# Start-up rework: warm-up matmuls, bias-vector products packed into two PSUM banks, gain loads moved to the GpSimd queue, and input transposes interleaved with them

A Trainium2 kernel in raw Bass, reviewed for correctness before it was run.

## The reference

~~~python
import math
import jax, jax.numpy as jnp
from jax import lax
import numpy as np
D_MODEL = 1024
BATCH = 1
SEQ = 512
DEPTH = 1
HEAD_DIM = 64
ATTN_GROUPS = ((128, 1), (512, 4), (2048, 16))
HEADS_PER_GROUP = 4
N_ATTN_HEADS = HEADS_PER_GROUP * len(ATTN_GROUPS)
ATTN_WIDTH = N_ATTN_HEADS * HEAD_DIM
ATTN_OUT_WIDTH = HEADS_PER_GROUP * HEAD_DIM
CONV_WIDTH = D_MODEL
CONV_K = 3
N_BUCKETS = 32
MAX_DISTANCE = 2048
N_EXPERTS = 32
TOP_K = 4
D_EXPERT = D_MODEL
SWIGLU_LIMIT = 7.0
SWIGLU_ALPHA = 1.702
MOE_BLOCK = 128
EPS = 1e-6
IN_SPLITS = (CONV_WIDTH, CONV_WIDTH, CONV_WIDTH, ATTN_WIDTH, ATTN_WIDTH, ATTN_WIDTH, D_MODEL, D_MODEL)
IN_WIDTH = sum(IN_SPLITS)
IN_CUTS = tuple(int(c) for c in np.cumsum(IN_SPLITS)[:-1])
kernel_name = "hybrid_gated_conv_dilated_attn_moe"
def rms_norm(x, g):
    xf = x.astype(jnp.float32)
    y = xf * lax.rsqrt(jnp.mean(xf * xf, axis=-1, keepdims=True) + EPS)
    return (y * g.astype(jnp.float32)).astype(x.dtype)
def t5_causal_bucket(dist):
    max_exact = N_BUCKETS // 2
    d = jnp.maximum(dist.astype(jnp.float32), 1.0)
    large = max_exact + (jnp.log(d / max_exact) / math.log(MAX_DISTANCE / max_exact)
                         * (N_BUCKETS - max_exact)).astype(jnp.int32)
    large = jnp.minimum(large, N_BUCKETS - 1)
    return jnp.where(dist < max_exact, dist, large)
def dilated_window_attention(q, k, v, rel_bias_g, window, dil):
    B, S, H, Dh = q.shape
    blk = window // dil
    L = -(-S // (dil * blk)) * blk
    pad = L * dil - S
    nblk = L // blk
    def to_blocks(t):
        t = jnp.pad(t, ((0, 0), (0, pad), (0, 0), (0, 0))).reshape(B, L, dil, H, Dh)
        return t.transpose(0, 2, 3, 1, 4).reshape(B, dil, H, nblk, blk, Dh)
    def with_prev(t):
        prev = jnp.pad(t, ((0, 0), (0, 0), (0, 0), (1, 0), (0, 0), (0, 0)))[:, :, :, :-1]
        return jnp.concatenate([prev, t], axis=4)
    qb = to_blocks(q)
    kw = with_prev(to_blocks(k))
    vw = with_prev(to_blocks(v))
    qi = jnp.arange(blk)[:, None]
    kj = jnp.arange(2 * blk)[None, :]
    delta = qi + blk - kj
    band = (delta >= 0) & (delta <= blk)
    valid = band[None] & ((jnp.arange(nblk)[:, None, None] > 0) | (kj[None] >= blk))
    bucket = t5_causal_bucket(jnp.clip(delta, 0, blk) * dil)
    bias = rel_bias_g[bucket].transpose(2, 0, 1).astype(jnp.float32)
    logits = jnp.einsum('brhnqd,brhnkd->brhnqk', qb, kw,
                        preferred_element_type=jnp.float32) * (Dh ** -0.5)
    logits = logits + bias[:, None]
    logits = jnp.where(valid, logits, -jnp.inf)
    m = jnp.max(logits, axis=-1, keepdims=True)
    p = jnp.exp(logits - m)
    s = jnp.sum(p, axis=-1, keepdims=True)
    o = jnp.einsum('brhnqk,brhnkd->brhnqd', p, vw.astype(jnp.float32)) / s
    lse = (m + jnp.log(s))[..., 0]
    o = o.reshape(B, dil, H, L, Dh).transpose(0, 3, 1, 2, 4).reshape(B, L * dil, H, Dh)[:, :S]
    lse = lse.reshape(B, dil, H, L).transpose(0, 3, 1, 2).reshape(B, L * dil, H)[:, :S]
    return o, lse
def token_mixer(h, w_in, q_norm_g, k_norm_g, rel_bias, conv_w, w_branch_conv, w_branch_attn, w_out):
    B, S, _ = h.shape
    proj = h @ w_in
    c_b, c_c, c_x, q, k, v, g_conv, g_attn = jnp.split(proj, IN_CUTS, axis=-1)
    u = c_c * c_x
    u = lax.conv_general_dilated(u, conv_w.reshape(CONV_K, 1, CONV_WIDTH).astype(u.dtype),
                                 window_strides=(1,), padding=[(CONV_K - 1, 0)],
                                 dimension_numbers=('NWC', 'WIO', 'NWC'),
                                 feature_group_count=CONV_WIDTH)
    y_conv = (c_b * u) @ w_branch_conv
    q = rms_norm(q.reshape(B, S, N_ATTN_HEADS, HEAD_DIM), q_norm_g)
    k = rms_norm(k.reshape(B, S, N_ATTN_HEADS, HEAD_DIM), k_norm_g)
    v = v.reshape(B, S, N_ATTN_HEADS, HEAD_DIM)
    outs, lses = [], []
    for gi, (window, dil) in enumerate(ATTN_GROUPS):
        hs = slice(gi * HEADS_PER_GROUP, (gi + 1) * HEADS_PER_GROUP)
        o_g, lse_g = dilated_window_attention(q[:, :, hs], k[:, :, hs], v[:, :, hs],
                                              rel_bias[:, hs], window, dil)
        outs.append(o_g)
        lses.append(lse_g)
    outs = jnp.stack(outs, axis=0)
    wts = jax.nn.softmax(jnp.stack(lses, axis=0), axis=0)
    o = jnp.sum(wts[..., None] * outs, axis=0).astype(h.dtype)
    y_attn = o.reshape(B, S, ATTN_OUT_WIDTH) @ w_branch_attn
    merged = jax.nn.sigmoid(g_conv) * y_conv + jax.nn.sigmoid(g_attn) * y_attn
    return merged @ w_out
def moe(h, w_router, b_router, w_gate_up, b_gate_up, w_down, b_down):
    B, S, D = h.shape
    T = B * S
    TK = T * TOP_K
    hf = h.reshape(T, D)
    logits = (hf @ w_router + b_router).astype(jnp.float32)
    top_vals, top_idx = lax.top_k(logits, TOP_K)
    gates = jax.nn.softmax(top_vals, axis=-1).astype(h.dtype)
    flat_e = top_idx.reshape(-1)
    flat_tok = jnp.arange(TK, dtype=jnp.int32) // TOP_K
    order = jnp.argsort(flat_e, stable=True)
    sorted_e = flat_e[order]
    sorted_tok = flat_tok[order]
    sorted_w = gates.reshape(-1)[order]
    counts = jax.ops.segment_sum(jnp.ones((TK,), jnp.int32), flat_e, num_segments=N_EXPERTS)
    start = jnp.cumsum(counts) - counts
    pcounts = (counts + MOE_BLOCK - 1) // MOE_BLOCK * MOE_BLOCK
    pend = jnp.cumsum(pcounts)
    poff = pend - pcounts
    dest = poff[sorted_e] + (jnp.arange(TK, dtype=jnp.int32) - start[sorted_e])
    p_max = TK + N_EXPERTS * MOE_BLOCK
    n_blocks = p_max // MOE_BLOCK
    row_tok = jnp.full((p_max,), T, jnp.int32).at[dest].set(sorted_tok)
    hp = jnp.concatenate([hf, jnp.zeros((1, D), hf.dtype)], axis=0)
    xs = hp[row_tok].reshape(n_blocks, MOE_BLOCK, D)
    block_e = jnp.clip(jnp.searchsorted(pend, jnp.arange(n_blocks) * MOE_BLOCK, side='right'),
                       0, N_EXPERTS - 1)
    def expert_block(args):
        xb, e = args
        gu = xb @ w_gate_up[e] + b_gate_up[e]
        gate, up = gu[:, :D_EXPERT], gu[:, D_EXPERT:]
        gate = jnp.minimum(gate, SWIGLU_LIMIT)
        up = jnp.clip(up, -SWIGLU_LIMIT, SWIGLU_LIMIT)
        act = (up + 1) * (gate * jax.nn.sigmoid(SWIGLU_ALPHA * gate))
        return act @ w_down[e] + b_down[e]
    ys = lax.map(expert_block, (xs, block_e)).reshape(p_max, D)
    y_assign = ys[dest] * sorted_w[:, None]
    out = jax.ops.segment_sum(y_assign, sorted_tok, num_segments=T)
    return out.reshape(B, S, D)
def setup_inputs(seed: int = 0) -> dict:
    key = jax.random.key(seed)
    ks = jax.random.split(key, 20)
    f32 = jnp.float32
    nrm = lambda k, shape, scale: jax.random.normal(k, shape, f32) * scale
    return {
        "x": nrm(ks[0], (BATCH, SEQ, D_MODEL), 1.0),
        "norm1_g": 1.0 + nrm(ks[1], (DEPTH, D_MODEL), 0.01),
        "w_in": nrm(ks[2], (DEPTH, D_MODEL, IN_WIDTH), D_MODEL ** -0.5),
        "q_norm_g": 1.0 + nrm(ks[3], (DEPTH, HEAD_DIM), 0.01),
        "k_norm_g": 1.0 + nrm(ks[4], (DEPTH, HEAD_DIM), 0.01),
        "rel_bias": nrm(ks[5], (N_BUCKETS, N_ATTN_HEADS), 0.1),
        "conv_w": nrm(ks[6], (DEPTH, CONV_K, CONV_WIDTH), CONV_K ** -0.5),
        "w_branch_conv": nrm(ks[7], (DEPTH, CONV_WIDTH, D_MODEL), CONV_WIDTH ** -0.5),
        "w_branch_attn": nrm(ks[8], (DEPTH, ATTN_OUT_WIDTH, D_MODEL), ATTN_OUT_WIDTH ** -0.5),
        "w_out": nrm(ks[9], (DEPTH, D_MODEL, D_MODEL), D_MODEL ** -0.5),
        "norm2_g": 1.0 + nrm(ks[10], (DEPTH, D_MODEL), 0.01),
        "w_router": nrm(ks[11], (DEPTH, D_MODEL, N_EXPERTS), D_MODEL ** -0.5),
        "b_router": nrm(ks[12], (DEPTH, N_EXPERTS), 0.01),
        "w_gate_up": nrm(ks[13], (DEPTH, N_EXPERTS, D_MODEL, 2 * D_EXPERT), D_MODEL ** -0.5),
        "b_gate_up": nrm(ks[14], (DEPTH, N_EXPERTS, 2 * D_EXPERT), 0.01),
        "w_down": nrm(ks[15], (DEPTH, N_EXPERTS, D_EXPERT, D_MODEL), D_EXPERT ** -0.5),
        "b_down": nrm(ks[16], (DEPTH, N_EXPERTS, D_MODEL), 0.01),
    }
def reference(x, norm1_g, w_in, q_norm_g, k_norm_g, rel_bias, conv_w, w_branch_conv,
              w_branch_attn, w_out, norm2_g, w_router, b_router, w_gate_up, b_gate_up,
              w_down, b_down):
    for l in range(DEPTH):
        h = rms_norm(x, norm1_g[l])
        x = x + token_mixer(h, w_in[l], q_norm_g[l], k_norm_g[l], rel_bias, conv_w[l],
                            w_branch_conv[l], w_branch_attn[l], w_out[l])
        h = rms_norm(x, norm2_g[l])
        x = x + moe(h, w_router[l], b_router[l], w_gate_up[l], b_gate_up[l],
                    w_down[l], b_down[l])
    return x
_drawn_inputs = setup_inputs
def setup_inputs(seed=0):
    import zlib
    import numpy as np
    out = dict(_drawn_inputs(seed))
    spreads = {}
    factors = {'q_norm_g': 6.342, 'k_norm_g': 8.0, 'rel_bias': 2.986, 'b_gate_up': 8.0, 'b_down': 8.0}
    for name, (base, spread) in spreads.items():
        noise = np.random.default_rng([zlib.crc32(name.encode()), seed]).standard_normal(out[name].shape)
        drawn = base * np.exp(spread * noise) if base else spread * noise
        out[name] = __import__('jax').numpy.asarray(drawn.astype(out[name].dtype))
    for name, factor in factors.items():
        out[name] = (out[name] * factor).astype(out[name].dtype)
    return out
~~~

## The kernel before

This version passed the check below.

Parts that the change does not touch are left out, as marked.

~~~python
import math
from contextlib import ExitStack
import numpy as np
import concourse.bass as bass
from concourse import mybir
F32 = mybir.dt.float32
F32R = mybir.dt.float32r
BF16 = mybir.dt.bfloat16
U32 = mybir.dt.uint32
ALU = mybir.AluOpType
ACT = mybir.ActivationFunctionType
AX = mybir.AxisListType
P = 128
D = 1024
S = 512
NB = S // P
KD = D // P
DH = 64
HPG = 4
NG = 3
NH = HPG * NG
QT = NH * DH // P
AW = NH * DH
NE = 32
TOPK = 4
LIMIT = 7.0
ALPHA = 1.702
EPS = 1e-6
BUCKETS = 32
WINDOWS = ((128, 1), (512, 4), (2048, 16))
MAXDIST = 2048
NEG = -1e30
NSH = 2 * NB - 1
VEC = 2 * P
MAXOVER = S * TOPK // (P + 1)
MAXBLK = NE + MAXOVER
NCOL = MAXBLK + 1
OUT_OF_RANGE = 1 << 14
RAW = 3
UN = 4
XRAW, XUN = 6, 8
CH = 2048
UH = CH // 2
AHEAD = 3
C_ID, C_TRI, C_BLK, C_ONE, C_IOTA = 0, 128, 256, 384, 512
C_TOK, C_RMOD, C_SPARE, C_REC = 640, 648, 649, 650
NREC = NB * TOPK
C_END = C_REC + NREC
FILL = 11
EARLY = 3
BUSY = 14
NUP, NDOWN = 4, 2
OVER_STEPS = 4
def constants():
    c = np.zeros((P, C_END), np.float32)
    p = np.arange(P)
    c[:, C_ID:C_ID + P] = np.eye(P)
    c[:, C_TRI:C_TRI + P] = p[:, None] < p[None, :]
    c[:, C_BLK:C_BLK + P] = (p[:, None] // DH == p[None, :] // DH) / DH
    c[:, C_ONE:C_ONE + P] = 1.0
    c[:, C_IOTA:C_IOTA + P] = p[None, :] + 1
    for b in range(NB):
        token = NB * p + b
        c[:, C_TOK + 2 * b] = token // 256 * 256 - OUT_OF_RANGE
        c[:, C_TOK + 2 * b + 1] = token % 256
        for k in range(TOPK):
            c[:, C_REC + TOPK * b + k] = NB * p + b
# ... lines 68 to 76 left out
def bucket_rows():
    n = np.arange(VEC) - (P - 1)
    rows = np.zeros((BUCKETS + 1, NSH + 2, VEC), np.float32)
    for v in range(NSH + 2):
        g = max(0, v - NSH + 1)
        window, dil = WINDOWS[g]
        dist = -NB * n + (NB - 1 - v if g == 0 else 0)
        ok = (dist >= 0) & (dist <= window) & (dist % dil == 0)
        rows[bucket(np.maximum(dist, 0)), v, np.arange(VEC)] = ok
        rows[BUCKETS, v] = np.where(ok, 0.0, NEG)
    return rows.reshape(BUCKETS + 1, -1)
def weight_chunks():
    order = [("q", i) for i in range(3)] + [("k", i) for i in range(3)] + [("v", i) for i in range(3)]
# ... lines 90 to 97 left out
CHUNKS = weight_chunks()
NF = len(CHUNKS)
UF = 2 * NF
CPE = 12
UPE = 2 * CPE
GBANK = (0, 1, 2, 3, 0, 1, 3, 0)
PAIRS = HPG // 2 * NB
IN_COL = {"cb": 0, "cc": D, "cx": 2 * D, "q": 3 * D, "k": 3 * D + AW, "v": 3 * D + 2 * AW,
# ... lines 106 to 128 left out
STEPS = front_steps()
LATER = {STEPS[i + 1][1]: CHUNKS[n // 2][1] for i, (kind, n) in enumerate(STEPS[:-1])
# ... lines 131 to 151 left out
EVENTS = tile_events()
EV = {(kind, i): n for n, (kind, i, _, _) in enumerate(EVENTS)}
FREED = []
for _kind, _i, _bank, _eng in EVENTS:
    FREED.append((_eng, 1 + sum(e == _eng for e, _ in FREED)))
DONE = {}
# ... lines 158 to 160 left out
BEFORE = []
for _n, _e in enumerate(EVENTS):
    BEFORE.append(max((m for m in range(_n) if EVENTS[m][2] == _e[2]), default=None))
def hybrid_block(nc, x, norm1_g, w_in, q_norm_g, k_norm_g, rel_bias, conv_w, w_branch_conv,
# ... lines 165 to 167 left out
    with ctx:
        def sb(name, shape, dt=F32):
            return ctx.enter_context(nc.sbuf_tensor(name, shape, dt))
        def sem(name):
            return ctx.enter_context(nc.semaphore(name))
        vec_dram = nc.dram_tensor("toeplitz_vectors", (NH, (NSH + 2) * VEC), F32, kind="Internal").ap()
        h2_dram = nc.dram_tensor("expert_inputs", (S, D), F32, kind="Internal").ap()
        bias_dram = nc.dram_tensor("expert_biases", (NE, NUP + NDOWN, 3, 512), BF16, kind="Internal").ap()
        slot_dram = nc.dram_tensor("slot_records", (P * NCOL, 2), U32, kind="Internal").ap()
        ps = ctx.enter_context(nc.psum_tensor("ps", [P, 8, 512], F32))
# ... lines 178 to 195 left out
        with nc.sbuf_tensor("hT", [P, 2, KD, S], F32R) as hT:
# ... lines 197 to 236 left out
        br_sb = tail[:, 1888:1920]
        tb1 = r3[:, 0:HPG * NSH * P].rearrange("p (h n) -> p h n", h=HPG)
        tb23 = r3[:, HPG * NSH * P:].rearrange("p (h g n) -> p h g n", h=HPG, g=2)
        bpart = r3[0:3 * NE, 0:D].bitcast(BF16)
        braw = r3[0:3 * NE, D:3 * D]
        btmp = r3[0:3 * NE, 3 * D:4 * D].bitcast(BF16)
        squares = r3[:, 4 * D:4 * D + 256]
        lgT = r3[:, 4 * D + 256:4 * D + 256 + P]
        brow = r3[:, D:D + D // 2].bitcast(BF16)
        cu = work[:, 0:1024].rearrange("p (m s) -> p m s", m=2)
        yv = work[:, 1024:2048].rearrange("p (m s) -> p m s", m=2)
        prob = work[:, 2048:3584].rearrange("p (e n) -> p e n", e=2)
        pT = r1[:, 3 * D:4 * D].rearrange("p (e n) -> p e n", e=2)
        pT23 = work[:, 3584:4096].rearrange("p (e n) -> p e n", e=2)
        relm = work[0:BUCKETS + 1, 3584:3584 + NH]
        stage = work[0:34 + KD, 3600:3728]
        h2T = work[:, :].rearrange("p (k s) -> p k s", k=KD)
        act = work[:, 0:1024].rearrange("p (m n) -> p m n", m=2)
        u1b, sgb = work[:, 1024:1536], [work[:, 1536:2048], work[:, 2048:2560]]
        hot = work[:, 2560:2560 + EARLY * 256].bitcast(BF16).rearrange("p (e b n) -> p e b n", e=EARLY, b=NB)
        byexp = work[:, 0:512].rearrange("p (b k e) -> p b k e", b=NB, k=TOPK)
        byoff = work[:, 512:1024].rearrange("p (b k e) -> p b k e", b=NB, k=TOPK)
        ov1 = work[:, 3072:3072 + MAXOVER * NE].rearrange("p (j e) -> p j e", e=NE)
        xTh, xTl = xT[:, 0:KD], xT[:, KD:2 * KD]
        sq_hi, sq_lo = oT[:, 0, :, :], oT[:, 1, :, :]
        head_mean = zT[:, 0, 0, 0:P]
        aT = oT[:, :, :, :].rearrange("p a b (c n) -> p (a b c) n", n=P)
        aTh, aTl = aT[:, 0:KD], aT[:, KD:2 * KD]
        bk_A, bk_B, bk_D, bk_T = 0, 2, 4, 6
        x_in = [sem(f"x_in{b}") for b in range(NB)]
        id_in, c_in = sem("id_in"), sem("c_in")
        st_in = sem("st_in")
        bk_in = sem("bk_in")
        vec_out = sem("vec_out")
        tb_in = sem("tb_in")
        rawin = [sem(f"raw_in{r}") for r in range(RAW)]
        xraw_in = [sem(f"xraw_in{r}") for r in range(XRAW)]
        split_hi = sem("split_hi")
        split_lo = sem("split_lo")
        used = sem("used")
        relset = sem("relset")
        pe_small = sem("pe_small")
        small_rd = sem("small_rd")
        pe_vec = sem("pe_vec")
        vec_rd = sem("vec_rd")
        ssq = sem("ssq")
        eps_ok = sem("eps_ok")
        rstd_s = sem("rstd_s")
# ... lines 285 to 330 left out
        BEGIN, ACT0, ACT1, ROWS0, ROWS1 = range(5)
        FIRST_ROWS = 3
        def tile(g, which):
            return 4 * g + (1 + which)
        def hi_tile(g, which):
            return 4 * g + which
        def unit_base(g):
            return UF if isinstance(g, int) and g == 0 else UPE * g + (UF - 8)
        w_in_v = w_in[0].rearrange("(k p) n -> p k n", p=P)
        w_bc_v = w_branch_conv[0].rearrange("(k p) n -> p k n", p=P)
        w_ba_v = w_branch_attn[0].rearrange("(k p) n -> p k n", p=P)
        w_out_v = w_out[0].rearrange("(k p) n -> p k n", p=P)
        x_v = x[0].rearrange("(i b) d -> i b d", b=NB)
        out_v = out[0:S].rearrange("(i b) d -> i b d", b=NB)
        h2_v = h2_dram.rearrange("(i b) d -> i b d", b=NB)
        def front_source(c):
            name, i = CHUNKS[c]
            cols = slice(256 * i, 256 * i + 256)
            if name == "wba":
                return w_ba_v
            if name == "wbc":
                return w_bc_v[:, :, cols]
            if name == "wo":
                return w_out_v[:, :, cols]
            return w_in_v[:, :, IN_COL[name] + 256 * i:IN_COL[name] + 256 * i + 256]
        def raw_unit(n, slot):
            half = raw[:, slot, UH * (n % 2):UH * (n % 2) + UH]
            if n < UF and CHUNKS[n // 2][0] == "wba":
                return raw[:, slot, :].rearrange("p (k n) -> p k n", k=2)[:, :, 512 * (n % 2):512 * (n % 2) + 512]
            return half
        def expert_raw(g, c):
# ... lines 362 to 372 left out
            if slot < UN:
                return (w_hi, w_lo)[i][:, slot:slot + 2, :].rearrange("p u h -> p (u h)")
            return zT[:, i, 2 * (slot - UN):2 * (slot - UN) + 4, :].rearrange("p k s -> p (k s)")
        def packed(t, n):
            if n < UF and CHUNKS[n // 2][0] == "wba":
                return t[:, n % UN, :].rearrange("p (k n) -> p k n", k=2)
            return t[:, n % UN, :]
        def toeplitz(head, g):
            v0 = 0 if g == 0 else NSH + g - 1
            nv = NSH if g == 0 else 1
            base = vec_dram[head:head + 1, VEC * v0:VEC * v0 + 1]
            return bass.AP(base.tensor, base.offset, [[1, P], [VEC, nv], [1, P]])
        block = ctx.enter_context(nc.Block())
        @block.sync
        def _(sp):
            sp.dma_start(bk_sb, buckets).then_inc(bk_in, 16)
            sp.dma_start(relm[0:BUCKETS, :], rel_bias).then_inc(bk_in, 16)
            sp.dma_start(ident, consts[:, C_ID:C_ID + P]).then_inc(id_in, 16)
            sp.dma_start(stage[0:8, :], norm1_g[0].rearrange("(k p) -> k p", p=P)).then_inc(st_in, 16)
            sp.dma_start(stage[34:34 + KD, :], norm2_g[0].rearrange("(k p) -> k p", p=P)).then_inc(st_in, 16)
            sp.dma_start(stage[8:32, :], conv_w[0].rearrange("t (k p) -> (t k) p", p=P)).then_inc(st_in, 16)
            for half in range(2):
                sp.dma_start(stage[32:33, DH * half:DH * half + DH], q_norm_g).then_inc(st_in, 16)
                sp.dma_start(stage[33:34, DH * half:DH * half + DH], k_norm_g).then_inc(st_in, 16)
            for b in range(NB):
                sp.dma_start(xin[:, b, :], x_v[:, b, :]).then_inc(x_in[b], 16)
            def load_front(c):
                if c >= RAW:
                    sp.wait_ge(split_lo, 2 * (c - RAW) + 2)
                dst = raw[:, c % RAW, :].rearrange("p (k n) -> p k n", k=2 if CHUNKS[c][0] == "wba" else KD)
                sp.dma_start(dst, front_source(c)).then_inc(rawin[c % RAW], 16)
            for c in range(RAW):
                load_front(c)
                if c == 0:
                    sp.dma_start(cst[:, C_ID + P:C_END], consts[:, C_ID + P:C_END]).then_inc(c_in, 16)
            sp.wait_ge(vec_rd, 5)
            sp.dma_start(vec_dram, vec_sb).then_inc(vec_out, 16)
            sp.wait_ge(vec_out, 16)
            sp.wait_ge(records_ok, 1)
            sp.dma_start(slot_dram.rearrange("(p c) i -> p c i", p=P), slots[:, 2:NCOL + 2, :]).then_inc(slots_set, 16)
            for h in range(HPG):
# ... lines 414 to 416 left out
            for c in range(RAW, NF):
# ... lines 418 to 426 left out
                if CHUNKS[c] == ("wo", 3):
                    sp.wait_ge(merged_ok, KD)
                    for b in range(NB):
                        sp.dma_start(x2[:, b, :], x_v[:, b, :]).then_inc(x2_in, 16)
                    sp.dma_start(g2b, bass.AP(
                        norm2_g.tensor, norm2_g.offset, [[0, P], [1, D]])).then_inc(g2_in, 16)
                    sp.dma_start(wr_sb, w_router[0].rearrange("(k p) e -> p k e", p=P)).then_inc(wr_in, 16)
                    sp.dma_start(br_sb, bass.AP(b_router.tensor, b_router.offset, [[0, P], [1, NE]])).then_inc(wr_in, 16)
            def load_expert(g, c, e, first=False, what=None):
                dst, slot, _ = expert_raw(g, c)
                if not first:
                    sp.wait_ge(split_lo, unit_base(g) + (2 * c - 2 * XRAW + 2))
                c = c if what is None else what
                if c < 8:
                    src = w_gate_up[0][bass.ds(e, 1)].rearrange("o (p k) n -> p (o k) n", p=P)[:, c, :]
# ... lines 442 to 463 left out
            for c in range(RAW):
                load_expert(0, c, 0, first=True)
            sp.wait_ge(split_lo, UF)
            for c in range(RAW, XRAW):
                load_expert(0, c, 0, first=True)
            sp.wait_ge(bias_kept, 16 * 6)
            up_bias(0)
# ... lines 471 to 486 left out
            for c in range(4):
                load_expert(nblk, c, last_e, what=8 + c)
            sp.wait_ge(used, unit_base(nblk) - 11)
            down_bias(last_e)
        @block.tensor
        def _(pe):
            def bank_free(ev):
                before = BEFORE[ev]
                if before is not None:
                    eng, n = FREED[before]
                    pe.wait_ge(freed[eng], n)
            def three(dst, a_hi, a_lo, b_hi, b_lo, start, stop):
                pe.matmul(dst, a_hi, b_hi, start=start, stop=False)
                pe.matmul(dst, a_hi, b_lo, start=False, stop=False)
                return pe.matmul(dst, a_lo, b_hi, start=False, stop=stop)
            pe.wait_ge(id_in, 16)
            pe.wait_ge(st_in, 16 * 7)
            pe.transpose(ps[:, 7, 0:34 + KD], stage, ident[0:34 + KD, 0:34 + KD]).then_inc(pe_small, 1)
            pe.wait_ge(bk_in, 32)
            pe.wait_ge(relset, 1)
            nv = (NSH + 2) * VEC
            for j in range(5):
                w = min(512, nv - 512 * j)
                pe.matmul(ps[0:NH, j, 0:w], relm, bk_sb[:, 512 * j:512 * j + w],
                          start=True, stop=True).then_inc(pe_vec, 1)
            pe.wait_ge(vec_rd, 5)
            pe.wait_ge(small_rd, 1)
            for b in range(NB):
                pe.wait_ge(xn_ok, b + 1)
                for k in range(KD):
                    last = pe.transpose(ps[:, k, P * b:P * b + P], xin[:, b, P * k:P * k + P], ident)
                    if b == NB - 1:
                        last.then_inc(done, 1)
            def unit(n, tiles=(0, 1), rows=range(NB)):
                name, i = CHUNKS[n // 2]
                if 0 in tiles:
                    pe.wait_ge(split_lo, n + 1)
                wh, wl = w_hi[:, n % UN, :], w_lo[:, n % UN, :]
                h = n % 2
                if name == "wba":
                    wh = wh.rearrange("p (k n) -> p k n", k=2)
                    wl = wl.rearrange("p (k n) -> p k n", k=2)
                    pe.wait_ge(oT_lo, PAIRS)
                    for m in range(4):
                        ev = EV[("wba", 4 * h + m)]
                        bank_free(ev)
                        c = slice(P * m, P * m + P)
                        for k in range(2):
                            last = three(ps[:, EVENTS[ev][2], :], wh[:, k, c], wl[:, k, c],
# ... lines 536 to 539 left out
                if name in ("v", "wo"):
                    src = hT if name == "v" else zT
                    for b in rows:
                        ev = EV[(name, 4 * i + b)]
                        if h == 0:
                            bank_free(ev)
                        for k in range(4):
                            kk = 4 * h + k
                            if name == "wo" and b == 0:
                                pe.wait_ge(merged_lo, kk + 1)
                            c = slice(P * b, P * b + P)
                            last = three(ps[:, EVENTS[ev][2], 0:256], src[:, 0, kk, c], src[:, 1, kk, c],
                                         wh[:, k, :], wl[:, k, :], kk == 0, kk == KD - 1)
# ... lines 553 to 568 left out
            def square_sums(j):
# ... lines 570 to 574 left out
                pe.matmul(ps[:, EVENTS[ev][2], :], head_mean, sq_lo[:, j % 2, :],
                          start=False, stop=True).then_inc(done, 1)
            def scores(n):
                pair, b = divmod(n, NB)
# ... lines 579 to 614 left out
            for kind, n in STEPS:
# ... lines 616 to 625 left out
                elif kind == "PV":
                    values(n)
            def turn_gained(k, rows):
                pe.wait_ge(gained_ok, NB * (k // 2) + rows[-1] + 1)
                for b in rows:
                    last = pe.transpose(ps[:, 4 + GBANK[k], P * b:P * b + P], h2[:, b, P * k:P * k + P], ident)
# ... lines 632 to 648 left out
            for k in range(4):
                logits(k)
            unit(UF - 1, rows=(2, 3)).then_inc(used, 1)
            for k in (4, 5):
                logits(k)
# ... lines 654 to 659 left out
            pe.wait_ge(logitsT_ok, 1)
            pe.transpose(ps[:, 1, 0:P], lgT, ident).then_inc(logit_rows_pe, 1)
            pe.wait_ge(const_h, 3)
            pe.wait_ge(chosen_ok, 1)
# ... lines 664 to 686 left out
            pe.matmul(ps[:, 3, NE:2 * NE], nb_all, cst[0:NE, C_TRI:C_TRI + NE], start=True, stop=False)
            pe.matmul(ps[:, 3, NE:2 * NE], nb_all, ident[0:NE, 0:NE], start=False, stop=True).then_inc(offsets_pe, 1)
            def turn_rows(half):
                for k in range(4):
# ... lines 691 to 785 left out
            for s in range(2):
                c = slice(512 * s, 512 * s + 512)
                for k in range(KD - 2, KD):
                    pe.wait_ge(split_lo, unit_base(nblk) + (k + 1))
# ... lines 790 to 793 left out
        def _(sc):
            def split(n):
                sc.wait_ge(rawin[(n // 2) % RAW], 16 * (n // 2 // RAW + 1))
                if n >= UN:
# ... lines 798 to 804 left out
            def turn_copy(k):
                sc.wait_ge(h2T_pe, k + 1)
                nc.scalar.activation(h2T[:, k, :], ps[:, 4 + GBANK[k], :], ACT.Copy).then_inc(h2T_a, 1)
            sc.wait_ge(eps_ok, 1)
            nc.scalar.activation(stat[:, 30:31], stat[:, 31:32], ACT.Sqrt)
            for b in range(NB):
                sc.wait_ge(x_in[b], 16)
                if b >= 2:
                    sc.wait_ge(ssq, b - 1)
                nc.scalar.activation(work[:, 0:D] if b % 2 == 0 else work[:, D:2 * D], xin[:, b, :], ACT.Square,
                                     accum_out=stat[:, b:b + 1]).then_inc(ssq, 1)
                sc.wait_ge(ssq, b + 1)
                nc.scalar.activation(stat[:, 4 + b:5 + b], stat[:, b:b + 1], ACT.Sqrt, scale=1.0 / D,
                                     bias=stat[:, 31:32]).then_inc(rstd_s, 1)
            split(0)
            split(1)
            sc.wait_ge(small_rd, 1)
            for k in range(KD):
                sc.wait_ge(done, DONE[("xT", k)])
                nc.scalar.activation(hT[:, 0, k, :], ps[:, k, :], ACT.Copy, scale=small[:, k:k + 1]).then_inc(hi_ok, 1)
            for n in range(2, AHEAD):
                split(n)
            sc.wait_ge(c_in, 16)
            nc.scalar.activation(head_mean, cst[:, C_BLK:C_BLK + P], ACT.Copy).then_inc(mean_ok, 1)
            def conv_hi(t):
                sc.wait_ge(freed["dve"], FREED[EV[("cb", t)]][1])
                nc.scalar.activation(zT[:, 0, t, :], yv[:, t % 2, :], ACT.Copy).then_inc(z_hi, 1)
            for kind, n in STEPS:
                if kind == "unit":
                    if n + AHEAD < UF:
                        split(n + AHEAD)
                    name, i = CHUNKS[n // 2]
                    if name == "wba":
                        for m in range(4):
# ... lines 839 to 960 left out
            nblk = sc.value_load(ublk[0:1, NCOL:NCOL + 1], min_val=NE, max_val=MAXBLK)
            def turned(g, which, dst, bank):
                sc.wait_ge(turned_pe, tile(g, which))
                nc.scalar.activation(dst, ps[:, bank, :].rearrange("p (k n) -> p k n", n=P),
# ... lines 965 to 1011 left out
            store_y(nblk, unit_base(nblk), nblk)
            turned(nblk, ACT1, aTh[:, 4:8, :], bk_T + 1)
            split_expert(nblk, 3)
            store_y(nblk, unit_base(nblk) + (KD - 1), nblk + 1, 1)
        @block.vector
        def _(ve):
            links = [0]
            def link(ins):
                links[0] += 1
                ins.then_inc(chain, 1)
                ve.wait_ge(chain, links[0])
            def split(n):
                ve.wait_ge(split_hi, n + 1)
                nc.vector.tensor_tensor(packed(w_lo, n), raw_unit(n, (n // 2) % RAW), packed(w_hi, n).bitcast(F32),
                                        ALU.subtract).then_inc(split_lo, 1)
            nc.vector.memset(stat[:, 24:25], LIMIT)
            nc.vector.memset(stat[:, 25:26], ALPHA * LIMIT)
            nc.vector.memset(stat[:, 31:32], EPS).then_inc(eps_ok, 1)
            nc.vector.memset(uix[:, :], 0).then_inc(ix_set, 1)
            nc.vector.memset(slots[:, :, 1], 0)
            nc.vector.memset(relm[BUCKETS:BUCKETS + 1, :], 1.0).then_inc(relset, 1)
            def vector_row(j):
                w = min(512, (NSH + 2) * VEC - 512 * j)
                ve.wait_ge(pe_vec, j + 1)
                nc.vector.tensor_copy(vec_sb[:, 512 * j:512 * j + w], ps[0:NH, j, 0:w]).then_inc(vec_rd, 1)
            ve.wait_ge(pe_small, 1)
            link(nc.vector.tensor_copy(small[:, :], ps[:, 7, 0:34 + KD]))
            nc.vector.tensor_scalar(small[:, 32:33], small[:, 32:33], DH ** -0.5, None, ALU.mult).then_inc(small_rd, 1)
            for j in range(3):
                vector_row(j)
            for b in range(NB):
                ve.wait_ge(rstd_s, b + 1)
                link(nc.vector.reciprocal(stat[:, 4 + b:5 + b], stat[:, 4 + b:5 + b]))
                nc.vector.tensor_scalar(xin[:, b, :], xin[:, b, :], stat[:, 4 + b:5 + b], None,
                                        ALU.mult).then_inc(xn_ok, 1)
                if b < 2:
                    vector_row(3 + b)
            split(0)
            split(1)
            ve.wait_ge(small_rd, 1)
            for k in range(KD):
                ve.wait_ge(hi_ok, k + 1)
                nc.vector.scalar_tensor_tensor(hT[:, 1, k, :], ps[:, k, :], small[:, k:k + 1],
                                               hT[:, 0, k, :].bitcast(F32), ALU.mult,
                                               ALU.subtract).then_inc(freed["dve"], 1)
            for n in range(2, AHEAD):
                split(n)
            ve.wait_ge(c_in, 16)
            nc.vector.tensor_copy(slots[:, :, 0], cst[:, C_SPARE:C_SPARE + 1].to_broadcast([P, NCOL + 2])
                                  ).then_inc(records_ok, 1)
            nc.vector.tensor_copy(rec[:, :, 0], cst[:, C_REC:C_END]).then_inc(records_ok, 1)
            def split_expert(g, c):
                chunk, _, _ = expert_raw(g, c)
                ve.wait_ge(split_hi, unit_base(g) + (2 * c + 2))
                nc.vector.tensor_tensor(expert_pair(1, c), chunk, expert_pair(0, c).bitcast(F32),
                                        ALU.subtract).then_inc(split_lo, 2)
            def turn_copy(k):
                ve.wait_ge(h2T_pe, k + 1)
                nc.vector.tensor_copy(h2T[:, k, :], ps[:, 4 + GBANK[k], :]).then_inc(h2T_d, 1)
            def convolve(m, t):
                u, y = cu[:, m, :], yv[:, m, :]
                tap = [small[:, 8 + KD * i + t:9 + KD * i + t] for i in range(3)]
                link(nc.vector.tensor_scalar(y, u, tap[2], None, ALU.mult))
                def add(dst, src, w):
                    link(nc.vector.scalar_tensor_tensor(dst, src, w, dst, ALU.mult, ALU.add))
                add(y[:, P:S], u[:, 0:S - P], tap[1])
                add(y[:, 1:P], u[:, S - P:S - 1], tap[1])
                add(y[:, 2 * P:S], u[:, 0:S - 2 * P], tap[0])
                y2, u2 = [a.rearrange("p (b n) -> p b n", b=NB) for a in (y, u)]
                nc.vector.scalar_tensor_tensor(y2[:, 0:2, 1:P], u2[:, 2:4, 0:P - 1], tap[0], y2[:, 0:2, 1:P],
                                               ALU.mult, ALU.add).then_inc(conv_ok, 1)
            def conv_product(n, t):
                ev = EV[("cb", t)]
                ve.wait_ge(used, n + 1)
                ve.wait_ge(conv_ok, t + 1)
                nc.vector.tensor_tensor(yv[:, t % 2, :], yv[:, t % 2, :], ps[:, EVENTS[ev][2], :],
                                        ALU.mult).then_inc(freed["dve"], 1)
            def conv_lo(t):
                ve.wait_ge(z_hi, t + 1)
                nc.vector.tensor_tensor(zT[:, 1, t, :], yv[:, t % 2, :], zT[:, 0, t, :].bitcast(F32),
                                        ALU.subtract).then_inc(z_lo, 1)
            for kind, n in STEPS:
                if kind == "unit":
# ... lines 1095 to 1107 left out
                    if name in ("v", "wo"):
                        for b in range(NB):
# ... lines 1110 to 1122 left out
                            else:
# ... lines 1124 to 1131 left out
                                nc.vector.tensor_tensor(h2[:, b, 256 * i:256 * i + 256], dst,
                                                        g2b[:, 256 * i:256 * i + 256], ALU.mult).then_inc(gained_ok, 1)
                        if name == "wo" and i == 2:
                            split_expert(0, 0)
                        continue
                    for m in range(2):
# ... lines 1138 to 1144 left out
                        if name == "cx":
# ... lines 1146 to 1148 left out
                            nc.vector.tensor_tensor(cu[:, m, :], cu[:, m, :], ps[:, EVENTS[ev][2], :],
                                                    ALU.mult).then_inc(freed["dve"], 1)
                        if name == "cx" and m == 1:
                            ve.wait_ge(freed["dve"], FREED[ev][1])
# ... lines 1153 to 1158 left out
                        if name == "wbc":
# ... lines 1160 to 1164 left out
                            nc.vector.tensor_tensor(t1[:, t, :], cu[:, m, :], ps[:, EVENTS[ev][2], :],
                                                    ALU.mult).then_inc(freed["dve"], 1)
                        if name == "ga":
                            ve.wait_ge(freed["act"], FREED[EV[("ga", t)]][1])
# ... lines 1169 to 1173 left out
                elif kind == "ss":
# ... lines 1175 to 1183 left out
                    if j < QT:
                        dst = dst[:, :, ::-1]
                    nc.vector.scalar_tensor_tensor(dst, a, g, b, ALU.mult, ALU.mult).then_inc(freed["dve"], 1)
                elif kind == "M":
                    pair, b = divmod(n, NB)
                    heads = slice(2 * pair, 2 * pair + 2)
                    if n == 0:
                        ve.wait_ge(tb_in, 16 * NH)
                    else:
                        ve.wait_ge(probsT_pe, n)
# ... lines 1194 to 1199 left out
                    ve.wait_ge(logits_ok, n + 1)
                    nc.vector.tensor_scalar(stat[:, 8:10], stat[:, 10:12], -1.0, None, ALU.mult).then_inc(negmax_ok, 1)
                    for m in range(2 if n in LATER else 0):
                        conv_product(2 * CHUNKS.index(("cb", LATER[n])) + 1, 2 * LATER[n] + m)
# ... lines 1204 to 1224 left out
            for b in range(2):
                nc.vector.tensor_scalar(h2[:, b, :], h2[:, b, :], stat[:, 16 + b:17 + b], None,
                                        ALU.mult).then_inc(h2_d, 1)
            ve.wait_ge(logit_rows_pe, 1)
            link(nc.vector.tensor_tensor(lgt, ps[:, 1, 0:P].rearrange("p (b e) -> p b e", b=NB),
# ... lines 1230 to 1249 left out
            def gates():
# ... lines 1251 to 1253 left out
                nc.vector.tensor_tensor(rec[:, :, 1].bitcast(F32).rearrange("p (b k) -> p b k", b=NB), gate,
                                        stat[:, 20:24].unsqueeze(2).to_broadcast([P, NB, TOPK]),
                                        ALU.mult).then_inc(records_ok, 1)
            def block_offsets():
                link(nc.vector.tensor_tensor(byoff.rearrange("p b k e -> p (b k) e"), oh,
# ... lines 1259 to 1304 left out
            def gate_part(g, half):
                ve.wait_ge(sigmoid_ok, 2 * g + (half + 1))
                nc.vector.scalar_tensor_tensor(sgb[half], ps[:, bk_A + half, :], LIMIT, sgb[half], ALU.min,
                                               ALU.mult).then_inc(gate_up_ok, 1)
            def up_part(g, half):
                ve.wait_ge(used, unit_base(g) + 16)
# ... lines 1311 to 1316 left out
                nc.vector.scalar_tensor_tensor(act[:, half, :], u1b, 1.0, sgb[half], ALU.add,
                                               ALU.mult).then_inc(act_ok, 1)
            def turned(g, which, hi, lo, bank):
                ve.wait_ge(turned_hi, hi_tile(g, which))
                nc.vector.tensor_tensor(lo, ps[:, bank, :].rearrange("p (k n) -> p k n", n=P), hi.bitcast(F32),
# ... lines 1322 to 1349 left out
                turn_block(g, 2)
            turned(nblk, ACT0, aTh[:, 0:4, :], aTl[:, 0:4, :], bk_T)
            turned(nblk, ACT1, aTh[:, 4:8, :], aTl[:, 4:8, :], bk_T + 1)
            split_expert(nblk, 2)
            split_expert(nblk, 3)
        @block.gpsimd
        def _(gp):
            links = [0]
            def link(ins):
                links[0] += 1
                ins.then_inc(pchain, 1)
                gp.wait_ge(pchain, links[0])
            gp.sem_inc(rows_free, 2)
            gp.sem_inc(row_column_ok, 1)
            gp.sem_inc(column_ok, 1)
            gp.wait_ge(c_in, 16)
            def bias_parts(n, rows, width):
                hi, mid, wide = bpart[:, 0:width], btmp[:, 0:width], braw[:, 0:width]
                gp.wait_ge(bias_in, 16 * 3 * (n + 1))
                link(nc.gpsimd.tensor_copy(hi, wide))
                link(nc.gpsimd.tensor_tensor(wide, wide, hi, ALU.subtract))
                link(nc.gpsimd.tensor_copy(mid, wide))
                link(nc.gpsimd.tensor_copy(hi[NE:2 * NE, :], mid[NE:2 * NE, :]))
                link(nc.gpsimd.tensor_tensor(wide, wide, mid, ALU.subtract))
                nc.gpsimd.tensor_copy(hi[2 * NE:3 * NE, :], wide[2 * NE:3 * NE, :]).then_inc(bias_parts_ok, 1)
                gp.wait_ge(bias_parts_ok, n + 1)
                for part in range(3):
                    gp.dma_start(bias_dram[:, rows, part, :], hi[NE * part:NE * part + NE, :].rearrange(
                        "e (r n) -> e r n", n=512)).then_inc(bias_kept, 16)
                gp.wait_ge(bias_kept, 16 * 3 * (n + 1))
            bias_parts(0, slice(0, NUP), 2 * D)
            bias_parts(1, slice(NUP, NUP + NDOWN), D)
            gp.wait_ge(h2_out, 16 * NB)
            gp.wait_ge(h2T_pe, KD)
            last_token = gp.to_reg(S - 1)
            def gather(col=0):
                nc.gpsimd.indirect_dma_start(
                    out=xs, out_offset=None, in_=h2_dram,
                    in_offset=bass.IndirectOffsetOnAxis(ap=uix[:, col:col + 1], axis=0),
                    bounds_check=last_token, oob_is_err=False).then_inc(xs_in, 16)
# ... lines 1390 to 1398 left out
            def place_records():
# ... lines 1400 to 1402 left out
                gp.wait_ge(lookups_ok, 2)
                nc.gpsimd.tensor_scalar(over1, r16, P + 0.5, None, ALU.is_gt)
                nc.gpsimd.tensor_scalar(over2, r16, 2 * P + 0.5, None, ALU.is_gt)
                nc.gpsimd.tensor_scalar(over3, r16, 3 * P + 0.5, None, ALU.is_gt)
                link(nc.gpsimd.tensor_tensor(o16v, o16v, e16, ALU.subtract))
# ... lines 1408 to 1416 left out
                link(nc.gpsimd.tensor_tensor(o16, o16, over2, ALU.add))
                nc.gpsimd.tensor_scalar(record_at[:, :], o16, -float(NCOL + 1), None, ALU.add).then_inc(places_ok, 1)
                gp.wait_ge(places_ok, 1)
            place_records()
            gp.wait_ge(records_ok, 3)
            gp.wait_ge(slots_set, 16)
            for n in range(NREC):
                nc.gpsimd.indirect_dma_start(
                    out=slot_dram, out_offset=bass.IndirectOffsetOnAxis(ap=record_at[:, n:n + 1], axis=0),
                    in_=rec[:, n, :], in_offset=None).then_inc(slots_out, 16)
            gp.wait_ge(turned_pe, tile(1, BEGIN))
            gather(4)
# ... lines 1429 to 1439 left out
            def over_step(i):
# ... lines 1441 to 1450 left out
                if i == 3:
                    total(eb[:, over], ov1)
                    link(nc.gpsimd.tensor_scalar(eb[:, over], eb[:, over], 1.0, float(NE), ALU.add, ALU.min))
                    nc.gpsimd.tensor_scalar(ublk[:, 0:NCOL], eb, -1.0, None, ALU.add).then_inc(over_ok, 1)
                    gp.wait_ge(over_ok, 1)
            gp.wait_ge(blocks_ok, 2)
# ... lines 1457 to 1464 left out
            def scatter(g, earlier, outputs):
# ... lines 1466 to 1471 left out
                nc.gpsimd.indirect_dma_start(
                    out=out, out_offset=bass.IndirectOffsetOnAxis(ap=uix[:, 1:2], axis=0),
                    in_=ysb, in_offset=None, compute_op=ALU.add).then_inc(y_out, 16)
            def stored(blocks):
                gp.wait_ge(y_out, 16 * blocks)
# ... lines 1477 to 1493 left out
INS = ["x", "norm1_g", "w_in", "q_norm_g", "k_norm_g", "rel_bias", "conv_w", "w_branch_conv", "w_branch_attn",
       "w_out", "norm2_g", "w_router", "b_router", "w_gate_up", "b_gate_up", "w_down", "b_down"]
def kernel(**inputs):
# ... lines 1497 to 1503 left out
    for name, a in given.items():
        arrays[f"in_{name}"] = a
        args.append(nc.dram_tensor(f"in_{name}", a.shape, mybir.dt.from_np(a.dtype), kind="ExternalInput").ap())
    args.append(nc.dram_tensor("out", (S + P, D), F32, kind="ExternalOutput").ap())
# ... lines 1508 to 1511 left out
~~~

## The change

The change shortens the kernel's opening. It issues the four x loads earlier, moves the seven small gain and tap loads to the GpSimd queue, and keeps TensorE busy with throwaway bf16 matmuls while data arrives. The five relative-bias products are packed into banks 7 and 6, so transposes of the first x blocks can fill banks 0 to 5 early. The second weight split is delayed on ScalarE and VectorE so that the first half of hT is produced sooner.

~~~diff
--- before.py
+++ after.py
@@ -48,8 +48,9 @@
 C_END = C_REC + NREC
 FILL = 11
 EARLY = 3
 BUSY = 14
+FIRST_BUSY = 12
 NUP, NDOWN = 4, 2
 OVER_STEPS = 4
 def constants():
     c = np.zeros((P, C_END), np.float32)
@@ -261,12 +262,14 @@
         sq_hi, sq_lo = oT[:, 0, :, :], oT[:, 1, :, :]
         head_mean = zT[:, 0, 0, 0:P]
         aT = oT[:, :, :, :].rearrange("p a b (c n) -> p (a b c) n", n=P)
         aTh, aTl = aT[:, 0:KD], aT[:, KD:2 * KD]
+        warm = r3[:, 0:256].bitcast(BF16)
         bk_A, bk_B, bk_D, bk_T = 0, 2, 4, 6
         x_in = [sem(f"x_in{b}") for b in range(NB)]
         id_in, c_in = sem("id_in"), sem("c_in")
         st_in = sem("st_in")
+        warm_set = sem("warm_set")
         bk_in = sem("bk_in")
         vec_out = sem("vec_out")
         tb_in = sem("tb_in")
         rawin = [sem(f"raw_in{r}") for r in range(RAW)]
@@ -342,8 +345,11 @@
         w_out_v = w_out[0].rearrange("(k p) n -> p k n", p=P)
         x_v = x[0].rearrange("(i b) d -> i b d", b=NB)
         out_v = out[0:S].rearrange("(i b) d -> i b d", b=NB)
         h2_v = h2_dram.rearrange("(i b) d -> i b d", b=NB)
+        def vector_place(j):
+            rows = slice(NE * (j % 4), NE * (j % 4) + NH)
+            return rows, 7 if j < 4 else 6, min(512, (NSH + 2) * VEC - 512 * j)
         def front_source(c):
             name, i = CHUNKS[c]
             cols = slice(256 * i, 256 * i + 256)
             if name == "wba":
@@ -384,19 +390,17 @@
             return bass.AP(base.tensor, base.offset, [[1, P], [VEC, nv], [1, P]])
         block = ctx.enter_context(nc.Block())
         @block.sync
         def _(sp):
+            def load_x(b):
+                sp.dma_start(xin[:, b, :], x_v[:, b, :]).then_inc(x_in[b], 16)
+            load_x(0)
             sp.dma_start(bk_sb, buckets).then_inc(bk_in, 16)
             sp.dma_start(relm[0:BUCKETS, :], rel_bias).then_inc(bk_in, 16)
+            load_x(1)
             sp.dma_start(ident, consts[:, C_ID:C_ID + P]).then_inc(id_in, 16)
-            sp.dma_start(stage[0:8, :], norm1_g[0].rearrange("(k p) -> k p", p=P)).then_inc(st_in, 16)
-            sp.dma_start(stage[34:34 + KD, :], norm2_g[0].rearrange("(k p) -> k p", p=P)).then_inc(st_in, 16)
-            sp.dma_start(stage[8:32, :], conv_w[0].rearrange("t (k p) -> (t k) p", p=P)).then_inc(st_in, 16)
-            for half in range(2):
-                sp.dma_start(stage[32:33, DH * half:DH * half + DH], q_norm_g).then_inc(st_in, 16)
-                sp.dma_start(stage[33:34, DH * half:DH * half + DH], k_norm_g).then_inc(st_in, 16)
-            for b in range(NB):
-                sp.dma_start(xin[:, b, :], x_v[:, b, :]).then_inc(x_in[b], 16)
+            load_x(2)
+            load_x(3)
             def load_front(c):
                 if c >= RAW:
                     sp.wait_ge(split_lo, 2 * (c - RAW) + 2)
                 dst = raw[:, c % RAW, :].rearrange("p (k n) -> p k n", k=2 if CHUNKS[c][0] == "wba" else KD)
@@ -498,26 +502,35 @@
             def three(dst, a_hi, a_lo, b_hi, b_lo, start, stop):
                 pe.matmul(dst, a_hi, b_hi, start=start, stop=False)
                 pe.matmul(dst, a_hi, b_lo, start=False, stop=False)
                 return pe.matmul(dst, a_lo, b_hi, start=False, stop=stop)
-            pe.wait_ge(id_in, 16)
-            pe.wait_ge(st_in, 16 * 7)
-            pe.transpose(ps[:, 7, 0:34 + KD], stage, ident[0:34 + KD, 0:34 + KD]).then_inc(pe_small, 1)
+            pe.wait_ge(warm_set, 1)
+            for _ in range(FIRST_BUSY):
+                pe.matmul(ps[:, 5, :], warm[:, 0:P], warm, start=True, stop=True)
             pe.wait_ge(bk_in, 32)
             pe.wait_ge(relset, 1)
-            nv = (NSH + 2) * VEC
             for j in range(5):
-                w = min(512, nv - 512 * j)
-                pe.matmul(ps[0:NH, j, 0:w], relm, bk_sb[:, 512 * j:512 * j + w],
-                          start=True, stop=True).then_inc(pe_vec, 1)
-            pe.wait_ge(vec_rd, 5)
-            pe.wait_ge(small_rd, 1)
-            for b in range(NB):
+                rows, bank, w = vector_place(j)
+                last = pe.matmul(ps[rows, bank, 0:w], relm, bk_sb[:, 512 * j:512 * j + w], start=True, stop=True)
+                if j >= 3:
+                    last.then_inc(pe_vec, 1)
+            def turn_x(b, banks):
                 pe.wait_ge(xn_ok, b + 1)
-                for k in range(KD):
+                for k in banks:
                     last = pe.transpose(ps[:, k, P * b:P * b + P], xin[:, b, P * k:P * k + P], ident)
                     if b == NB - 1:
                         last.then_inc(done, 1)
+            pe.wait_ge(id_in, 16)
+            turn_x(0, range(6))
+            pe.wait_ge(st_in, 16 * 7)
+            pe.transpose(ps[:, 6, 256:290 + KD], stage, ident[0:34 + KD, 0:34 + KD]).then_inc(pe_small, 1)
+            turn_x(1, range(6))
+            pe.wait_ge(vec_rd, 5)
+            pe.wait_ge(small_rd, 1)
+            turn_x(0, (6, 7))
+            turn_x(1, (6, 7))
+            turn_x(2, range(KD))
+            turn_x(3, range(KD))
             def unit(n, tiles=(0, 1), rows=range(NB)):
                 name, i = CHUNKS[n // 2]
                 if 0 in tiles:
                     pe.wait_ge(split_lo, n + 1)
@@ -816,11 +829,12 @@
                 sc.wait_ge(ssq, b + 1)
                 nc.scalar.activation(stat[:, 4 + b:5 + b], stat[:, b:b + 1], ACT.Sqrt, scale=1.0 / D,
                                      bias=stat[:, 31:32]).then_inc(rstd_s, 1)
             split(0)
-            split(1)
             sc.wait_ge(small_rd, 1)
             for k in range(KD):
+                if k == 4:
+                    split(1)
                 sc.wait_ge(done, DONE[("xT", k)])
                 nc.scalar.activation(hT[:, 0, k, :], ps[:, k, :], ACT.Copy, scale=small[:, k:k + 1]).then_inc(hi_ok, 1)
             for n in range(2, AHEAD):
                 split(n)
@@ -1023,34 +1037,40 @@
             def split(n):
                 ve.wait_ge(split_hi, n + 1)
                 nc.vector.tensor_tensor(packed(w_lo, n), raw_unit(n, (n // 2) % RAW), packed(w_hi, n).bitcast(F32),
                                         ALU.subtract).then_inc(split_lo, 1)
+            nc.vector.memset(warm, 0).then_inc(warm_set, 1)
             nc.vector.memset(stat[:, 24:25], LIMIT)
             nc.vector.memset(stat[:, 25:26], ALPHA * LIMIT)
             nc.vector.memset(stat[:, 31:32], EPS).then_inc(eps_ok, 1)
             nc.vector.memset(uix[:, :], 0).then_inc(ix_set, 1)
             nc.vector.memset(slots[:, :, 1], 0)
             nc.vector.memset(relm[BUCKETS:BUCKETS + 1, :], 1.0).then_inc(relset, 1)
             def vector_row(j):
-                w = min(512, (NSH + 2) * VEC - 512 * j)
-                ve.wait_ge(pe_vec, j + 1)
-                nc.vector.tensor_copy(vec_sb[:, 512 * j:512 * j + w], ps[0:NH, j, 0:w]).then_inc(vec_rd, 1)
-            ve.wait_ge(pe_small, 1)
-            link(nc.vector.tensor_copy(small[:, :], ps[:, 7, 0:34 + KD]))
-            nc.vector.tensor_scalar(small[:, 32:33], small[:, 32:33], DH ** -0.5, None, ALU.mult).then_inc(small_rd, 1)
-            for j in range(3):
-                vector_row(j)
+                rows, bank, w = vector_place(j)
+                ve.wait_ge(pe_vec, 1 + j // 4)
+                nc.vector.tensor_copy(vec_sb[:, 512 * j:512 * j + w], ps[rows, bank, 0:w]).then_inc(vec_rd, 1)
+            def gains():
+                ve.wait_ge(pe_small, 1)
+                link(nc.vector.tensor_copy(small[:, :], ps[:, 6, 256:290 + KD]))
+                nc.vector.tensor_scalar(small[:, 32:33], small[:, 32:33], DH ** -0.5, None,
+                                        ALU.mult).then_inc(small_rd, 1)
             for b in range(NB):
                 ve.wait_ge(rstd_s, b + 1)
                 link(nc.vector.reciprocal(stat[:, 4 + b:5 + b], stat[:, 4 + b:5 + b]))
                 nc.vector.tensor_scalar(xin[:, b, :], xin[:, b, :], stat[:, 4 + b:5 + b], None,
                                         ALU.mult).then_inc(xn_ok, 1)
                 if b < 2:
-                    vector_row(3 + b)
+                    vector_row(2 * b)
+                    vector_row(2 * b + 1)
+                if b == 1:
+                    vector_row(4)
+                    gains()
             split(0)
-            split(1)
             ve.wait_ge(small_rd, 1)
             for k in range(KD):
+                if k == 4:
+                    split(1)
                 ve.wait_ge(hi_ok, k + 1)
                 nc.vector.scalar_tensor_tensor(hT[:, 1, k, :], ps[:, k, :], small[:, k:k + 1],
                                                hT[:, 0, k, :].bitcast(F32), ALU.mult,
                                                ALU.subtract).then_inc(freed["dve"], 1)
@@ -1361,8 +1381,14 @@
                 gp.wait_ge(pchain, links[0])
             gp.sem_inc(rows_free, 2)
             gp.sem_inc(row_column_ok, 1)
             gp.sem_inc(column_ok, 1)
+            gp.dma_start(stage[0:8, :], norm1_g[0].rearrange("(k p) -> k p", p=P)).then_inc(st_in, 16)
+            gp.dma_start(stage[34:34 + KD, :], norm2_g[0].rearrange("(k p) -> k p", p=P)).then_inc(st_in, 16)
+            gp.dma_start(stage[8:32, :], conv_w[0].rearrange("t (k p) -> (t k) p", p=P)).then_inc(st_in, 16)
+            for half in range(2):
+                gp.dma_start(stage[32:33, DH * half:DH * half + DH], q_norm_g).then_inc(st_in, 16)
+                gp.dma_start(stage[33:34, DH * half:DH * half + DH], k_norm_g).then_inc(st_in, 16)
             gp.wait_ge(c_in, 16)
             def bias_parts(n, rows, width):
                 hi, mid, wide = bpart[:, 0:width], btmp[:, 0:width], braw[:, 0:width]
                 gp.wait_ge(bias_in, 16 * 3 * (n + 1))
~~~

## The check

The check is the build for the chip, then a run in the instruction-level simulator with its race detector on. The run must end, and the outputs must be finite and agree with the reference within bounds. The ways it can end:

A. it passes
B. a data race: two accesses to the same memory (SBUF, PSUM or DRAM) that nothing orders, a PSUM bank conflict among them
C. a semaphore race: a wait that different increments can meet, or an increment or clear that is not ordered with a wait and can change what the wait sees
D. deadlock or hang: instructions wait on each other for ever, whether the build finds the cycle, the simulator stops, or the run times out
E. NaN or inf turns up in an output or on the way
F. wrong values: finite, but they differ from the reference by more than the check allows
G. a read of memory that was never written or still holds another tile's data, or an access out of bounds
H. the build refuses the kernel: no space, an operand or instruction that the hardware rules do not allow, or a check of the builder such as low-precision accumulation
I. the chip stops the program with an error

## The review, before the run

**Bank 6, the least trusted place.**
- `vector_place(4)` gives rows 0:12, bank 6, columns 0:256. The gains transpose writes `ps[:, 6, 256:290 + KD]`, which is columns 256:298 on all 128 partitions. The bytes are disjoint, but both touch bank 6 in quadrant 0.
- VectorE reads the first piece in `vector_row(4)`. TensorE writes the second in `pe.transpose(ps[:, 6, 256:290 + KD], stage, ...)`.
- Before that transpose, TensorE has waited on `warm_set`, `bk_in`, `relset`, `id_in`, `xn_ok >= 1` and `st_in >= 112`. The `xn_ok` value 1 comes from block 0, long before `vector_row(4)` in VectorE's stream. `pe.wait_ge(vec_rd, 5)` comes only after the transpose and `turn_x(1, range(6))`.
- In the other direction, `vector_row(4)` waits for `pe_vec >= 2`, the matmul before the transpose, and follows `rstd_s >= 2`, which does not depend on TensorE. `gains()` waits for `pe_small` only afterwards.
- So neither access is ordered before the other. The Trainium skill's PSUM page says a TensorE write and a VectorE read in one bank and quadrant collide even at different columns, and must be guarded by bank and quadrant.
- The transpose probably runs while VectorE is still on rows 0 to 3, so the two may not overlap in time. A detector that works from ordering would still report the pair.
- The old code put the gains in bank 7 and the five products in banks 0 to 4, so this pair is new.

**Bank 7.** Four products start at partitions 0, 32, 64 and 96, one quadrant each, so their `start=True` clears are separate. `pe_vec` becomes 1 at j=3, and TensorE completes matmuls in order, so j=0 to 2 are covered. Transposes into bank 7 come after `vec_rd >= 5`. Safe.

**Written bits in bank 6.** The transpose's start flag clears bits, not data. The old x transposes already packed four started writes into one bank and read them all. Values survive.

**Counts.**
- `st_in` gets 2 + 1 + 4 = 7 DMAs, 112, matching `16 * 7`.
- `vec_rd` reaches 5: two at b=0, three at b=1.
- `done` still gets eight increments, in bank order, from `turn_x(3, range(KD))`.
- Every (block, bank) pair is transposed once: blocks 0 and 1 as 0–5 then 6–7, blocks 2 and 3 whole.

**Deadlock.** `gains()` needs the gains transpose, which needs only block 0 scaled and the loads landed. `turn_x(1, ...)` needs `xn_ok` 2, issued before `gains()`. Blocks 2 and 3 follow `gains()` on VectorE, and nothing earlier on TensorE needs them. `split(1)` moves to k == 4 on both engines, so `split_hi` and `split_lo` keep their order. No cycle.

**`link` order.** The counter follows emission order on VectorE, so moving `gains()` is harmless.

**Warm-up.** `warm` is [128, 512] bf16, fully set before `warm_set`. Bank 5 is later overwritten by the same engine. Toeplitz loads into `r3` follow `vec_rd` 5, hence the warm reads. The definitions of `xin`, `bk_sb` and `vec_sb` are not shown; an alias with `r3` columns 0:256 would break this and cannot be excluded.

**Hardware rules.** The product has K = 33 and M = 12 with fp32 operands. The Trainium skill's TensorE page allows output column tiles at 0, 32, 64 and 96. The VectorE copy moves 12 partitions from a quadrant start to partition 0. Both look legal; a builder objection to the start at 96 is a small risk.

**Numerics.** The same products and transposes are computed. `vec_sb` columns and `small` columns keep their meaning.

Chances: A 0.31, B 0.52, C 0.02, D 0.02, E 0.01, F 0.03, G 0.02, H 0.06, I 0.01.

Forecast: B.

## The result

The version failed with a data race.

~~~text
PsumBankConflict: PSUM bank conflict (core 0): PE WRITE(ps) and the earlier DVE READ(ps) both use PSUM bank 6, partitions 0-31, and nothing orders them: the earlier instruction is DVE instruction #16 and engine PE is only synchronized with DVE instructions through #9. Two engines may not access one 2048-byte PSUM bank within the same 32-partition quadrant at the same time, reads included and whether or not their bytes overlap (here partitions 0-11 on DVE and 0-127 on PE): the bank is one single-ported RAM per partition and the hardware does not arbitrate. On trn2 the NEFF runs to completion and NRT reports TRAINIUM_NC_ERROR_TYPE_PSUM_COLLISION (NRT_EXEC_COMPLETED_WITH_ERR, code 1004), a colliding read can return corrupted data and a colliding Activation or DVE write is mostly dropped; measured for every pairing of a PE write, an Activation read or write and a DVE read or write in one block, clean across quadrants and across banks. Order the two with a semaphore wait, or put them on different banks. (neuron-cc's scheduler fences such pairs, in a pass concourse does not run; Tile serializes the accesses to each PSUM bank.)
Prior Instruction I-5192 : DVE TensorCopy wait:S[pe_vec]>=2 out=[dt.float32@r2_set+4352:[[6144, 12], [1, 256]]] in=[dt.float32@ps_set+3072:[[4096, 12], [1, 256]]]  update:S[vec_rd]++1
Current Instruction I-611 :  PE Matmult wait:S[st_in]>=112 out=[dt.float32@ps_set+3328:[[4096, 128], [1, 42]]] in=[dt.float32@cst_set:[[666, 42], [1, 42]], dt.float32@work_set+3600:[[4096, 42], [1, 128]]] start_tensor_calc=True stop_tensor_calc=True is_transpose=True tile_size=(64, 128) tile_position=(0, 0)  update:S[pe_small]++1
  Fi
~~~

## The repair

A later version passed the same check. Against the failing version:

~~~diff
--- before.py
+++ after.py
@@ -514,26 +514,26 @@
                 if j >= 3:
                     last.then_inc(pe_vec, 1)
             def turn_x(b, banks):
                 pe.wait_ge(xn_ok, b + 1)
                 for k in banks:
                     last = pe.transpose(ps[:, k, P * b:P * b + P], xin[:, b, P * k:P * k + P], ident)
                     if b == NB - 1:
                         last.then_inc(done, 1)
             pe.wait_ge(id_in, 16)
-            turn_x(0, range(6))
+            turn_x(0, range(5))
             pe.wait_ge(st_in, 16 * 7)
-            pe.transpose(ps[:, 6, 256:290 + KD], stage, ident[0:34 + KD, 0:34 + KD]).then_inc(pe_small, 1)
-            turn_x(1, range(6))
+            pe.transpose(ps[:, 5, 0:34 + KD], stage, ident[0:34 + KD, 0:34 + KD]).then_inc(pe_small, 1)
+            turn_x(1, range(5))
             pe.wait_ge(vec_rd, 5)
             pe.wait_ge(small_rd, 1)
-            turn_x(0, (6, 7))
-            turn_x(1, (6, 7))
+            turn_x(0, (5, 6, 7))
+            turn_x(1, (5, 6, 7))
             turn_x(2, range(KD))
             turn_x(3, range(KD))
             def unit(n, tiles=(0, 1), rows=range(NB)):
                 name, i = CHUNKS[n // 2]
                 if 0 in tiles:
                     pe.wait_ge(split_lo, n + 1)
                 wh, wl = w_hi[:, n % UN, :], w_lo[:, n % UN, :]
                 h = n % 2
                 if name == "wba":
@@ -1045,19 +1045,19 @@
             nc.vector.memset(uix[:, :], 0).then_inc(ix_set, 1)
             nc.vector.memset(slots[:, :, 1], 0)
             nc.vector.memset(relm[BUCKETS:BUCKETS + 1, :], 1.0).then_inc(relset, 1)
             def vector_row(j):
                 rows, bank, w = vector_place(j)
                 ve.wait_ge(pe_vec, 1 + j // 4)
                 nc.vector.tensor_copy(vec_sb[:, 512 * j:512 * j + w], ps[rows, bank, 0:w]).then_inc(vec_rd, 1)
             def gains():
                 ve.wait_ge(pe_small, 1)
-                link(nc.vector.tensor_copy(small[:, :], ps[:, 6, 256:290 + KD]))
+                link(nc.vector.tensor_copy(small[:, :], ps[:, 5, 0:34 + KD]))
                 nc.vector.tensor_scalar(small[:, 32:33], small[:, 32:33], DH ** -0.5, None,
                                         ALU.mult).then_inc(small_rd, 1)
             for b in range(NB):
                 ve.wait_ge(rstd_s, b + 1)
                 link(nc.vector.reciprocal(stat[:, 4 + b:5 + b], stat[:, 4 + b:5 + b]))
                 nc.vector.tensor_scalar(xin[:, b, :], xin[:, b, :], stat[:, 4 + b:5 + b], None,
                                         ALU.mult).then_inc(xn_ok, 1)
                 if b < 2:
                     vector_row(2 * b)
~~~

## Which parts matter

Each of these was run through the same check:

- only the part of the repair at lines 523 to 530 (from `turn_x(0, range(6))`) of the failing version: read memory that it had not written, or went out of bounds ("RuntimeError: Attempt to read data for psum tensor ps (id: 1) accessed memory that's uninitialized")
- only the part of the repair at lines 1054 to 1054 (from `link(nc.vector.tensor_copy(small[:, :], ps[:, 6, 256:290 + KD]))`) of the failing version: failed with a data race, as before

## Why

**The fault.** Bank 6 holds two things. `vector_place(4)` puts the last bias product at `ps[0:12, 6, 0:256]`, and `pe.transpose(ps[:, 6, 256:290 + KD], stage, ...)` puts the gains at columns 256 to 297 on all 128 partitions. No byte is shared, but both use the quadrant of partitions 0–31 of that bank. The report's offsets agree: 3072 is 6·512 and 3328 is 6·512 + 256.

VectorE reads the first piece in `vector_row(4)`; TensorE writes the second. The only `pe.wait_ge(vec_rd, 5)` stands after the transpose and after `turn_x(1, range(6))`, so it comes too late.

**The numbers in the message.** Count VectorE's instructions from 1, leaving waits out:
- Seven memsets are #1 to #7; the last increments `relset`.
- For b=0 the reciprocal is #8 and the `tensor_scalar` that makes `xn_ok` 1 is #9. Rows 0 and 1 are #10 and #11.
- For b=1 the reciprocal is #12 and the scaling is #13. Rows 2, 3 and 4 are #14, #15 and #16.

Before the gains transpose, the latest VectorE instruction TensorE has waited for comes through `pe.wait_ge(xn_ok, b + 1)` with b = 0. That is #9. The waits on `id_in` and `st_in` are for DMAs and order nothing on VectorE. Row 4 is #16, hence "only synchronized with DVE instructions through #9".

Nothing orders the pair the other way either. `vector_row(4)` precedes `gains()` in VectorE's stream, and `pe_small` is waited for only in `gains()`. The `pe_vec` value 2 comes from the product before the transpose.

In the earlier version the gains had bank 7 and the products banks 0 to 4, and the transpose came before the products in TensorE's stream.

**The repair.** The transpose now writes `ps[:, 5, 0:34 + KD]` and `gains()` reads the same place. At that stage VectorE touches bank 5 only in `gains()`. That read follows `pe_small`, and later TensorE writes to bank 5 follow `pe.wait_ge(small_rd, 1)`.

This needs bank 5 kept clear. `range(6)` therefore becomes `range(5)` for blocks 0 and 1, and `(6, 7)` becomes `(5, 6, 7)` after the two waits. Had `turn_x(1, range(6))` stayed, TensorE would write bank 5 while `gains()` might be reading it. Had `turn_x(0, range(6))` and its later `(6, 7)` stayed, block 0's columns 0:128 of bank 5 would be overwritten in part by the gains. No run tried either with the moved transpose. The warm-up matmuls also write bank 5, but earlier on the same engine.

This is a cure: the pair no longer shares a bank, and every new sharing of bank 5 between two engines is ordered by a semaphore.

**The parts.** With only the TensorE part, `gains()` still reads columns 256:298 of bank 6. Nothing has written them by then, because block 2's transposes, which would fill them, wait for `small_rd`. The run stopped on uninitialized PSUM. With only the VectorE line, the transpose still writes bank 6 and the race remains. The TensorE side removes the conflict, and the VectorE line must follow it. No changed line of the repair is unrelated.

**Another repair.** Moving `pe.wait_ge(vec_rd, 5)` above the gains transpose would also order the pair (not run). It closes no cycle, since rows 0 to 4 need only `pe_vec` and `rstd_s`.

**Not settled.** The report names the read as the earlier access. It does not say whether the two overlapped in time. The full message of the second partial run is not printed.

## On a chip

It could do harm on a chip whenever the two accesses overlap in time: the tool's message and the Trainium skill's PSUM page both say that such a pair raises a collision error (status 1004) and that the colliding read can return wrong data, here the last 256 columns of `vec_sb`. No line orders the two, so only timing keeps them apart. Nothing shown tells how often they would meet.

## The review in hindsight

The forecast was right, and so was the cause. The deciding step listed every wait TensorE passes before the gains transpose and noticed that "`pe.wait_ge(vec_rd, 5)` comes only after the transpose and `turn_x(1, range(6))`", then checked the other direction as well. The `xn_ok` value 1 it named is exactly the VectorE instruction #9 of the report.

One flaw is the guess "The transpose probably runs while VectorE is still on rows 0 to 3". The run listed VectorE's read as the earlier access. The guess does not mention the seven `st_in` loads, now issued on the GpSimd queue, that the transpose must wait for. The verdict did not rest on it.

A chance of 0.31 for passing was generous once both directions had been shown to be unordered.

## What to carry to other kernels

When PSUM pieces are packed into fewer banks, list every engine's access by bank and 32-partition quadrant, not by column, and find the wait that orders each pair, in one direction or the other. For a TensorE write, ask which VectorE instruction it has already waited for and whether the read lies at or before it; a wait placed after the write does not hold that write back. When a piece moves to another bank, move writer and reader together, and hold back other writes to the new bank until the reader has signalled.
